# A change to a kernel

A Trainium2 kernel in Tile for eight cores. Each change is traced through the code before it is run; then its result is given, and at the end why.

## The inputs

From the reference program:

~~~python
D_MODEL = 1024
BATCH = 1
SEQ = 256
DEPTH = 1
CHUNK = 64
Q_BLOCK = 128
POOL_WINDOWS = (2, 4, 8, 16)
N_POOL_GROUPS = len(POOL_WINDOWS)
POOL_WIDTH = D_MODEL // 2
POOL_GROUP = POOL_WIDTH // N_POOL_GROUPS
N_HEADS = 4
HEAD_DIM = D_MODEL // 16
V_HEAD_DIM = 2 * HEAD_DIM
QK_WIDTH = N_HEADS * 2 * HEAD_DIM
ATTN_WIDTH = N_HEADS * V_HEAD_DIM
ROT_DIM = HEAD_DIM // 4
ROPE_THETA = 500000.0
N_BRANCHES = 2
IN_WIDTH = POOL_WIDTH + 2 * QK_WIDTH + ATTN_WIDTH + N_BRANCHES * D_MODEL
N_EXPERTS = 32
TOP_K = 4
D_EXPERT = D_MODEL
SWIGLU_LIMIT = 7.0
SWIGLU_ALPHA = 1.702
NORM_EPS = 1e-6
kernel_name = "hybrid_pool_diffattn_moe_block"
_drawn_inputs = setup_float32
def setup_float32(seed: int = 0) -> dict:
    key = jax.random.key(0)
    ks = jax.random.split(key, 26)
    f32 = jnp.float32
    nrm = lambda k, shape, sc: jax.random.normal(k, shape, f32) * sc
    L, D, E, F = DEPTH, D_MODEL, N_EXPERTS, D_EXPERT
    return {
        "x": nrm(ks[0], (BATCH, SEQ, D), 1.0),
        "mix_norm_g": 1.0 + nrm(ks[1], (L, D), 0.05),
        "w_in": nrm(ks[2], (L, D, IN_WIDTH), D ** -0.5),
        "b_branch_gate": nrm(ks[3], (L, N_BRANCHES * D), 0.02),
        "pool_w": nrm(ks[4], (L, N_POOL_GROUPS, POOL_GROUP, POOL_GROUP), POOL_GROUP ** -0.5),
        "pool_scale": 1.0 + nrm(ks[5], (L, POOL_WIDTH), 0.1),
        "pool_up": nrm(ks[6], (L, POOL_WIDTH, D), POOL_WIDTH ** -0.5),
        "q_norm_g": 1.0 + nrm(ks[7], (L, HEAD_DIM), 0.05),
        "k_norm_g": 1.0 + nrm(ks[8], (L, HEAD_DIM), 0.05),
        "lambda_q1": nrm(ks[9], (L, HEAD_DIM), 0.1),
        "lambda_k1": nrm(ks[10], (L, HEAD_DIM), 0.1),
        "lambda_q2": nrm(ks[11], (L, HEAD_DIM), 0.1),
        "lambda_k2": nrm(ks[12], (L, HEAD_DIM), 0.1),
        "subln_g": 1.0 + nrm(ks[13], (L, V_HEAD_DIM), 0.05),
        "attn_up": nrm(ks[14], (L, ATTN_WIDTH, D), ATTN_WIDTH ** -0.5),
        "w_out": nrm(ks[15], (L, D, D), D ** -0.5),
        "ffn_norm_g": 1.0 + nrm(ks[16], (L, D), 0.05),
        "router_w": nrm(ks[17], (L, D, E), D ** -0.5),
        "router_b": nrm(ks[18], (L, E), 0.01),
        "exp_w_gate": nrm(ks[19], (L, E, D, F), D ** -0.5),
        "exp_b_gate": nrm(ks[20], (L, E, F), 0.02),
        "exp_w_up": nrm(ks[21], (L, E, D, F), D ** -0.5),
        "exp_b_up": nrm(ks[22], (L, E, F), 0.02),
        "exp_w_down": nrm(ks[23], (L, E, F, D), F ** -0.5),
        "exp_b_down": nrm(ks[24], (L, E, D), 0.02),
    }
def setup_float32(seed=0):
    import zlib
    import numpy as np
    out = dict(_drawn_inputs(seed))
    spreads = {}
    factors = {'b_branch_gate': 3.16,
     'lambda_k1': 5.419,
     'exp_b_gate': 7.054,
     'exp_b_up': 8.0,
     'exp_b_down': 6.691}
    for name, (base, spread) in spreads.items():
        noise = np.random.default_rng([zlib.crc32(name.encode()), seed]).standard_normal(out[name].shape)
        drawn = base * np.exp(spread * noise) if base else spread * noise
        out[name] = __import__('jax').numpy.asarray(drawn.astype(out[name].dtype))
    for name, factor in factors.items():
        out[name] = (out[name] * factor).astype(out[name].dtype)
    return out
def setup_inputs():
    return {k: jnp.asarray(v).astype(jnp.bfloat16) for k, v in setup_float32(0).items()}
~~~

## The kernel

This version passes the check below. Parts that the changes do not touch are left out, as marked.

~~~python
import numpy as np
import ml_dtypes
import concourse.bass as bass
from concourse import mybir
BF = mybir.dt.bfloat16
F32 = mybir.dt.float32
ALU = mybir.AluOpType
ACTF = mybir.ActivationFunctionType
AX = mybir.AxisListType
ALL8 = ("core_a", "core_b", "hbm")
NE = 4
CAP = 64
THR = 64
EPS = 1e-6
DEPTH = 1 << 20
EARLY = 1 << 20
BLOCKS = ((0, 512), (512, 768), (768, 1024))
def input_shard_spec():
    return {
        "w_out": (None, ALL8[:2], None),
        "pool_up": (None, None, ALL8[:2]),
        "attn_up": (None, None, ALL8[:2]),
        "exp_w_gate": (None, ALL8, None, None),
        "exp_b_gate": (None, ALL8, None),
        "exp_w_up": (None, ALL8, None, None),
        "exp_b_up": (None, ALL8, None),
        "exp_w_down": (None, ALL8, None, None),
        "exp_b_down": (None, ALL8, None),
    }
def _tables():
    bf = ml_dtypes.bfloat16
    core = np.zeros((8, 128, 352), np.float32)
    tok = np.arange(256)
    for c in range(8):
        half = c % 2
        own = half * 128 + np.arange(128)
        w = (2, 4, 8, 16)[c // 2]
        d = own[None, :] - tok[:, None]
        a = ((d >= 0) & (d < w)) / np.minimum(own[None, :] + 1, w) - (d == 0)
        core[c, :, 0:256] = a.reshape(2, 128, 128).transpose(1, 0, 2).reshape(128, 256)
        core[c, :, 256 + half] = 1.0
        for j in range(8):
            core[c, j, 258 + j] = 1.0
        for k in range(2):
            core[c, 8 + 8 * half + 2 * (c // 2) + k, 266 + k] = 0.5
        core[c, 24 + c // 2, 268] = 1.0
        core[c, :, 269] = c % 4 in (1, 2)
        core[c, :, 270] = c % 4 in (0, 3)
        core[c, :, 271 + c // 4] = 1.0
        core[c, {1: 0, 2: 1}.get(c % 4, 2), 275] = 1.0
        core[c, 2 * half:2 * half + 2, 274] = 1.0
        for h in range(2):
            for i in range(16):
                core[c, 16 * c + i, 288 + 32 * h + 16 * h + i] = 1.0
    com = np.zeros((128, 320), np.float32)
    p = np.arange(128)
    com[:, 0:128] = np.eye(128)
    com[:, 128:256] = (p[:, None] < p[None, :])
    for h in range(2):
        com[:, 256 + 32 * h + 16 * h: 256 + 32 * h + 16 * h + 16] = (p[:, None] % 16 == np.arange(16)[None, :])
    rot = 16
    inv = 500000.0 ** (-np.arange(0, rot, 2, dtype=np.float32) / np.float32(rot))
    ang = np.arange(256, dtype=np.float32)[:, None] * inv[None, :].astype(np.float32)
    cs = np.concatenate([np.cos(ang), np.sin(ang)], 1).astype(np.float32)
    f = np.zeros((128, 208), np.float32)
    f[:, 64:128] = np.where(np.arange(CAP) < THR, np.arange(1, CAP + 1), -1)[None, :]
    f[:, 128:192] = np.arange(1, CAP + 1)[None, :]
    f[:, 0:32] = cs.reshape(2, 128, 16).transpose(1, 0, 2).reshape(128, 32)
    f[:, 192:208] = -f[:, [8, 9, 10, 11, 12, 13, 14, 15, 24, 25, 26, 27, 28, 29, 30, 31]]
    f[:, 32:64] = np.arange(32)[None, :]
    msk = np.zeros((4, 512), np.float32)
    for j in range(4):
        msk[j, 0:128] = (np.arange(128) // 64 == j % 2)
        msk[j, 128:384] = np.where(tok // 64 > j, -30000.0, 0.0)
    for j in range(4):
        msk[j, 384 + 32 * j:416 + 32 * j] = 1.0
    return core.astype(bf), com.astype(bf), f, msk.astype(bf)
def kernel(tc, ins, outs):
    nc = tc.nc
    out = outs[0]
    core_np, com_np, f_np, m_np = _tables()
    t_core = nc.inline_tensor(core_np, name="t_core")
    t_com = nc.inline_tensor(com_np, name="t_com")
    t_m = nc.inline_tensor(m_np, name="t_m")
    t_f = nc.inline_tensor(f_np, name="t_f")
    pid = nc.sync.partition_id()
    gp = [list(range(8))]
    from contextlib import ExitStack
    with ExitStack() as st:
        cp = st.enter_context(tc.sbuf_pool(name="const", bufs=1))
# ... lines 91 to 93 left out
        def bank(i, shape, dt=F32, name="pb"):
            return pp.tile(shape, dt, name=f"{name}", tag=f"bank{i}")
        every = rp.tile([128, 8, 128], BF, name="every")
        big = rp.tile([128, 2048], BF, name="big")
        rs1 = rp.tile([128, 2, 1024], BF, name="rs1")
        H2 = rp.tile([128, 4, 2, 256], BF, name="H2")
        comb4 = rp.tile([128, 2, 4], F32, name="comb4")
        blocks = BLOCKS
# ... lines 102 to 104 left out
        rs2 += [rp.tile([128, 2, hi - lo], BF, name=f"rs2_{lo}")[:] for lo, hi in blocks[1:]]
        outg += [rp.tile([128, (hi - lo) // 128, 256], BF, name=f"outg_{lo}")[:] for lo, hi in blocks[1:]]
# ... lines 107 to 111 left out
        ones = cp.tile([128, 128], BF, name="ones")
        nc.vector.memset(ones[:], 1.0)
        half_c = cp.tile([128, 8], F32, name="half_c")
        nc.vector.memset(half_c[:], -0.5)
        epsc = cp.tile([128, 1], F32, name="epsc")
        nc.vector.memset(epsc[:], EPS)
        tl = cp.tile([128, 1], F32, name="tl")
        nc.scalar.activation(tl[:], epsc[:], ACTF.Sqrt)
        xt = cp.tile([128, 2, 1024], BF, name="xt", tag="A4", bufs=1)
        xr = ins["x"][0].rearrange("(h p) d -> p h d", p=128)
        for h in range(2):
            nc.sync.dma_start(out=xt[:, h, :], in_=xr[:, h, :])
        com = cp.tile([128, 320], BF, name="com")
        nc.scalar.dma_start(out=com[:], in_=t_com[:, :])
        core = cp.tile([128, 352], BF, name="core")
        nc.sync.dma_start(out=core[:], in_=t_core[bass.ds(pid, 1), :, :].rearrange("o p f -> p (o f)"))
        rows = cp.tile([28, 128], BF, name="rows")
        nc.scalar.dma_start(out=rows[0:8, :], in_=ins["mix_norm_g"][0].rearrange("(a p) -> a p", p=128))
        nc.scalar.dma_start(out=rows[8:24, :], in_=ins["b_branch_gate"][0].rearrange("(a p) -> a p", p=128))
        nc.scalar.dma_start(out=rows[24:28, :], in_=ins["pool_scale"][0].rearrange("(a p) -> a p", p=128))
        rowg = cp.tile([3, 64], BF, name="rowg")
        rowb = cp.tile([8, 128], BF, name="rowb")
        nc.vector.memset(rowb[:], 0.0)
        ident = com[:, 0:128]
        Lst = com[:, 128:256]
        onesf = cp.tile([128, 128], F32, name="onesf")
        nc.vector.memset(onesf[:], 1.0)
        ebias = cp.tile([128, 2, NE, 128], BF, name="ebias")
        bd = cp.tile([128, 1024], BF, name="bd")
        nc.vector.memset(ebias[:], 0.0)
        nc.vector.memset(bd[:], 0.0)
        w_in = ins["w_in"][0].rearrange("(a p) f -> p a f", p=128)
        wx = cp.tile([128, 8, 256], BF, name="wx", tag="q4", bufs=3)
        nc.sync.dma_start(out=wx[:], in_=w_in[:, :, bass.ds((pid % 4) * 512 + (pid // 4) * 256, 256)])
        wg = cp.tile([128, 8, 256], BF, name="wg", tag="q4", bufs=3)
        nc.sync.dma_start(out=wg[:], in_=w_in[:, :, bass.ds((pid % 2) * 1024 + (pid // 2) * 256 + 2048, 256)])
        cf = cp.tile([128, 208], F32, name="cf")
        nc.gpsimd.dma_start(out=cf[:], in_=t_f[:, :])
        iota = cf[:, 64:128]
        msk = cp.tile([4, 512], BF, name="msk")
        nc.gpsimd.dma_start(out=msk[:], in_=t_m[:, :])
        nc.gpsimd.dma_start(out=rowg[0:1, :], in_=ins["q_norm_g"][:, :])
        nc.gpsimd.dma_start(out=rowg[1:2, :], in_=ins["k_norm_g"][:, :])
        nc.gpsimd.dma_start(out=rowg[2:3, :], in_=t_m[0:1, 0:64])
        nc.gpsimd.dma_start(out=rowb[0:1, :], in_=ins["subln_g"][:, :])
        for i, n in enumerate(("lambda_q1", "lambda_k1", "lambda_q2", "lambda_k2")):
            nc.gpsimd.dma_start(out=rowb[1 + i:2 + i, 0:64], in_=ins[n][:, :])
        pw = cp.tile([128, 128], BF, name="pw")
        nc.sync.dma_start(out=pw[:], in_=ins["pool_w"][0, bass.ds(pid // 2, 1)].rearrange("o c d -> c (o d)"))
        up = cp.tile([128, 4, 256], BF, name="up")
        pid_p = nc.gpsimd.partition_id()
        with tc.If(pid_p % 2 == 0) as branch:
            nc.gpsimd.dma_start(out=up[:], in_=ins["pool_up"][0].rearrange("(g p) c -> p g c", p=128))
        with branch.Else():
            nc.gpsimd.dma_start(out=up[:], in_=ins["attn_up"][0].rearrange("(g p) c -> p g c", p=128))
        wo = cp.tile([128, 2, 1024], BF, name="wo", tag="q4", bufs=3)
        nc.sync.dma_start(out=wo[:], in_=ins["w_out"][0].rearrange("(k p) d -> p k d", p=128))
        rw = cp.tile([128, 4, 2, 32], BF, name="rw")
        nc.sync.dma_start(out=rw[:].rearrange("p c j e -> p c (j e)"),
                          in_=ins["router_w"][0].rearrange("(c i j) e -> i c (j e)", c=4, j=2))
        hG = [wp.tile([128, 1, 1024], BF, name=f"hG{i}", tag=f"hG{i}", bufs=1) for i in range(2)]
        hG = [t[:, 0, 512 * j:512 * j + 512].rearrange("p (k t) -> p k t", k=2) for t in hG for j in range(2)]
        wtiles = {}
        wlast = {}
        dmas = []
        def load(key, shape, src):
            t = wp.tile(shape, BF, name="w_%s_%d_%d_%d" % key, tag="w", bufs=54)
            d = nc.sync.dma_start(out=t[:], in_=src)
            dmas.append((d.ins, shape[1] * shape[2] * 256))
            total = 0
            for prev, size in reversed(dmas):
                total += size
                if total > (DEPTH if len(dmas) > 40 else EARLY):
                    tc.add_manual_dep(d.ins, prev.name, mybir.DependencyInfo(
                        mybir.DependencyClass.Sync, mybir.DependencyReason.DATA), reason="weight queue depth")
                    break
            wtiles[key] = t
        for e in range(NE):
# ... lines 190 to 197 left out
            else:
                for b, (lo, hi) in enumerate(blocks):
                    cuts = range(0, 9, 1024 // (hi - lo))
                    for f0, f1 in zip(cuts, cuts[1:]):
                        key = ("d", e, f0, 1000 + lo)
                        load(key, [128, f1 - f0, hi - lo], src[:, f0:f1, lo:hi])
                        for f in range(f0, f1):
                            wlast[lo, f] = wtiles[key][:, f - f0, :]
        def wdown(e, f, lo):
            if e < NE - 1:
                return wtiles["d", e, f, 0][:, 0, :], 0
            return wlast[lo, f], lo
        def after(d, e):
            tc.add_manual_dep(d.ins, e.ins.name, mybir.DependencyInfo(
                mybir.DependencyClass.NoSync, mybir.DependencyReason.DATA), reason="order")
            return d
        def after_h(d):
            return after(d, hd)
        def warm(n, d, b=7):
            pd = bank(b, [128, 256], name="pd")
            for _ in range(n):
                last = nc.tensor.matmul(pd[:], ones[:], com[:, 0:256], start=True, stop=True)
                if d is not None:
                    after(last, d)
            return last
        pd0 = bank(7, [128, 128], name="pd0")
        for _ in range(22):
            nc.tensor.matmul(pd0[:], ones[:], ones[:], start=True, stop=True)
        junk = cp.tile([128, 1024], BF, name="junk")
        ss1 = cp.tile([128, 2], F32, name="ss1")
        r1 = cp.tile([128, 2], F32, name="r1")
        def rsqrt_of(dst, ss, n, scale):
            nc.vector.tensor_scalar(dst, ss, scale, EPS, ALU.mult, ALU.add)
            return nc.gpsimd.tensor_tensor(dst, dst, half_c[0:dst.shape[0], 0:n], ALU.pow)
        colsT = cp.tile([128, 11], F32, name="colsT")
        gm1 = cp.tile([128, 8], F32, name="gm1")
# ... lines 234 to 236 left out
        half_f = cp.tile([128, 8], F32, name="half_f")
        nc.vector.tensor_copy(half_f[:, 0:2], core[:, 256:258])
        nc.vector.tensor_copy(half_f[:, 2:8], core[:, 269:275])
        hT = [cp.tile([128, 2, 256], BF, name=f"hT{i}", tag=f"hx{i}", bufs=1) for i in range(4)]
# ... lines 241 to 246 left out
        s3 = cp.tile([3, 128], BF, name="s3")
        nc.vector.tensor_copy(s3[:], core[0:3, 275:276].to_broadcast([3, 128]))
        gq = bank(6, [128, 64], name="gq")
        after(nc.tensor.matmul(gq[:], s3[:], rowg[:], start=True, stop=True), ht)
        pc2 = bank(6, [128, 3], name="pc2")
        after(nc.tensor.matmul(pc2[:], rows[:], core[0:28, 266:269], start=True, stop=True), ht)
        nc.vector.tensor_copy(colsT[:, 8:11], pc2[:])
        cm = cp.tile([128, 2, 24], F32, name="cm")
        cf16 = cf[:, 0:32].rearrange("p (h k) -> p h k", h=2)
        nc.vector.tensor_scalar(cm[:, :, 0:8], cf16[:, :, 0:8], half_f[:, 2:3], half_f[:, 3:4], ALU.mult, ALU.add)
        nc.vector.tensor_scalar(cm[:, :, 8:16], cf16[:, :, 8:16], half_f[:, 2:3], None, ALU.mult)
        nc.vector.tensor_scalar(cm[:, :, 16:24], cf[:, 192:208].rearrange("p (h k) -> p h k", h=2), half_f[:, 2:3],
                                None, ALU.mult)
        G = cp.tile([128, 2, 4, 64], F32, name="G", tag="t2", bufs=5)
        SN = cp.tile([128, 2, 4, 16], F32, name="SN")
        gq4 = gq[:].unsqueeze(1).to_broadcast([128, 4, 64])
        for h in range(2):
            after_h(nc.vector.tensor_copy(G[:, h], gq4))
            cs, sn, ns = (cm[:, h, o:o + 8].unsqueeze(1).to_broadcast([128, 4, 8]) for o in (0, 8, 16))
            g1, g2 = gq4[:, :, 0:8], gq4[:, :, 8:16]
            nc.vector.tensor_tensor(G[:, h, :, 0:8], g1, cs, ALU.mult)
# ... lines 268 to 274 left out
        r1q = cp.tile([128, 2], F32, name="r1q")
        nc.vector.tensor_tensor(r1q[:], r1[:], r1[:], ALU.mult)
        nc.vector.tensor_scalar(r1q[:], r1q[:], 1.0 / 64, None, ALU.mult)
        diag = cp.tile([128, 2, 128], F32, name="diag", tag="diag", bufs=1)
        for h in range(2):
            nc.vector.tensor_scalar(diag[:, h, :], ident, r1[:, h:h + 1], None, ALU.mult)
        r1x = cp.tile([128, 2, 2], F32, name="r1x")
# ... lines 282 to 290 left out
        isel = cp.tile([128, 2, 128], BF, name="isel")
        for h in range(2):
            nc.vector.tensor_scalar(isel[:, h, :], ident, half_f[:, h:h + 1], None, ALU.mult)
        uind = cp.tile([4, 128], BF, name="uind")
        after_h(nc.vector.tensor_scalar(uind[:], msk[:, 0:128], half_f[0:4, 7:8], None, ALU.mult))
        qT = cp.tile([128, 2, 128], BF, name="qT")
        nc.vector.memset(qT[:], 0.0)
        sq = cp.tile([128, 8, 64], F32, name="sq", tag="t2", bufs=5)
        qk4 = prj[:].rearrange("p h (j d) -> p (h j) d", d=64)
        nc.scalar.activation(sq[:], qk4, ACTF.Square)
        ssq = cp.tile([128, 8], F32, name="ssq")
        qn = cp.tile([128, 8, 64], F32, name="qn", tag="t2", bufs=5)
        qr = cp.tile([128, 8, 64], BF, name="qr", tag="qr", bufs=1)
        rt = cp.tile([128, 8, 16], F32, name="rt")
# ... lines 305 to 319 left out
        snd = cp.tile([128, 2, 2, 2, 2, 128], BF, name="snd", tag="B4", bufs=1)
# ... lines 321 to 330 left out
        colsB = cp.tile([128, 8], F32, name="colsB")
# ... lines 332 to 334 left out
        lp = cp.tile([64, 2], F32, name="lp")
# ... lines 336 to 338 left out
        s0 = cp.tile([8, 128], BF, name="s0")
        nc.vector.tensor_copy(s0[:], ident[0:8, 0:1].to_broadcast([8, 128]))
        pgs = bank(5, [128, 128], name="pgs")
        after(nc.tensor.matmul(pgs[:], s0[:], rowb[:], start=True, stop=True), ht)
        gsub = cp.tile([128, 128], F32, name="gsub")
        after(nc.scalar.mul(gsub[:], pgs[:], 0.8), sc)
        le = cp.tile([128, 2], F32, name="le")
        after(nc.scalar.activation(le[:], pls[:], ACTF.Exp), sc)
        lam = cp.tile([128, 1], F32, name="lam")
        nc.vector.tensor_scalar(lam[:], le[:, 1:2], le[:, 0:1], -0.2, ALU.subtract, ALU.add)
        prb = bank(5, [128, 256], name="prb")
        nc.tensor.matmul(prb[:], onesf[:], diag[:].rearrange("p h t -> p (h t)"), start=True, stop=True)
        rB = cp.tile([128, 256], F32, name="rB", tag="rB", bufs=1)
# ... lines 352 to 361 left out
        kT = cp.tile([128, 256], BF, name="kT")
# ... lines 363 to 374 left out
        pT = cp.tile([128, 128], BF, name="pT")
# ... lines 376 to 378 left out
        mine = cp.tile([128, 4, 2, 128], BF, name="mine")
        nc.scalar.activation(mine[:, :, 0, :], pyg[:].unsqueeze(1).to_broadcast([128, 4, 128]), ACTF.Copy, scale=colsT[:, 10:11])
        mx = cp.tile([128, 2], F32, name="mx")
        nc.vector.reduce_max(mx[:], psc[:], AX.X)
        nmx = cp.tile([128, 2], F32, name="nmx")
        nc.vector.tensor_scalar(nmx[:], mx[:], -0.125, None, ALU.mult)
        ex = cp.tile([128, 2, 256], BF, name="ex", tag="t1", bufs=1)
        sm = cp.tile([128, 2], F32, name="sm")
        eT = cp.tile([128, 2, 256], BF, name="eT", tag="qr", bufs=1)
# ... lines 388 to 400 left out
        rs = cp.tile([128, 2], F32, name="rs")
        nc.vector.reciprocal(rs[:], sm[:])
        nc.vector.tensor_tensor(rs[:, 1:2], rs[:, 1:2], lam[:], ALU.mult)
        o1 = cp.tile([128, 128], F32, name="o1")
        nc.vector.tensor_scalar(o1[:], po[:, 0, :], rs[:, 0:1], None, ALU.mult)
        nc.vector.scalar_tensor_tensor(o1[:], po[:, 1, :], rs[:, 1:2], o1[:], ALU.mult, ALU.add)
        so = cp.tile([128, 1], F32, name="so")
        nc.scalar.activation(junk[:, 0:128], o1[:], ACTF.Square, accum_out=so[:])
        rsqrt_of(so[:], so[:], 1, 1.0 / 128)
        ob = cp.tile([128, 128], BF, name="ob")
# ... lines 411 to 418 left out
        rb = cp.tile([1, 32], BF, name="rb")
        after(nc.gpsimd.dma_start(out=rb[:], in_=ins["router_b"][:, :]), pow1)
        g2r = cp.tile([4, 256], BF, name="g2r")
        after(nc.gpsimd.dma_start(out=g2r[:], in_=ins["ffn_norm_g"][0].rearrange("(c f) -> c f", c=4)), pow1)
        after(nc.gpsimd.dma_start(out=ebias[0:8, 0], in_=ins["exp_b_gate"][0].rearrange("e (a p) -> a e p", p=128)), pow1)
        after(nc.gpsimd.dma_start(out=ebias[0:8, 1], in_=ins["exp_b_up"][0].rearrange("e (a p) -> a e p", p=128)), pow1)
        after(nc.gpsimd.dma_start(out=bd[0:NE, :], in_=ins["exp_b_down"][0]), pow1)
        blk = cp.tile([128, 8, 64], BF, name="blk")
# ... lines 427 to 433 left out
        th = cp.tile([128, 2, 256], F32, name="th", tag="t2", bufs=5)
# ... lines 435 to 439 left out
        mT = cp.tile([128, 2, 256], BF, name="mT")
# ... lines 441 to 446 left out
        part = cp.tile([128, 2, 1024], BF, name="part", tag="B4", bufs=1)
# ... lines 448 to 453 left out
        for i in range(4):
            h, n = divmod(i, 2)
            if n == 0:
                nc.vector.tensor_scalar(part[:, h, 512 * n:512 * n + 512], pxs[i][:], 0.5, None, ALU.mult)
            else:
                nc.scalar.mul(part[:, h, 512 * n:512 * n + 512], pxs[i][:], 0.5)
        cc.remote_dma_broadcast_einops(rs1[:], part[:], remote_sem=S_R1, rearrange="R (S p) h c -> S (R p) h c")
        px2 = bank(0, [128, 256], name="px2")
        for first in (True, False):
            for q in range(4):
                for h in range(2):
                    lhs = core[:, 288 + 32 * h:320 + 32 * h] if first else com[:, 256 + 32 * h:288 + 32 * h]
                    rhs = (xt if first else rs1)[:, h, 256 * q:256 * q + 256]
                    nc.tensor.matmul(px2[32 * q:32 * q + 32, :], lhs, rhs, start=first and h == 0,
                                     stop=not first and h == 1, skip_group_check=True)
            if first:
                pg2 = bank(1, [128, 256], name="pg2")
                nc.tensor.matmul(pg2[:], msk[:, 384:512], g2r[:], start=True, stop=True)
                g2b = cp.tile([128, 256], F32, name="g2b", tag="diag", bufs=1)
                after(nc.scalar.copy(g2b[:], pg2[:]), mo)
                sumq = cp.tile([128, 4, 32], F32, name="sumq")
# ... lines 475 to 478 left out
        s2 = cp.tile([128, 2], F32, name="s2")
        nc.scalar.activation(junk[:, 0:256], px2[:], ACTF.Square, accum_out=s2[:, 0:1])
        x2 = cp.tile([128, 256], F32, name="x2")
# ... lines 482 to 484 left out
        xg = cp.tile([128, 256], F32, name="xg", tag="rB", bufs=1)
# ... lines 486 to 488 left out
        h2 = cp.tile([128, 256], BF, name="h2")
# ... lines 490 to 492 left out
        h2l = cp.tile([128, 256], BF, name="h2l")
# ... lines 494 to 497 left out
        h2T = cp.tile([128, 4, 128], BF, name="h2T", tag="t1", bufs=1)
# ... lines 499 to 506 left out
        lg = cp.tile([32, 32], F32, name="lg")
        nc.vector.tensor_copy(lg[:], pl[:])
        m8 = cp.tile([32, 8], F32, name="m8")
        nc.vector.max(m8[:], lg[:])
        i8 = cp.tile([32, 8], mybir.dt.uint32, name="i8")
        nc.vector.max_index(i8[:], m8[:], lg[:])
        i4 = cp.tile([32, 4], F32, name="i4")
        nc.vector.tensor_copy(i4[:], i8[:, 0:4])
        nm = cp.tile([32, 1], F32, name="nm")
        nc.vector.tensor_scalar(nm[:], m8[:, 0:1], -1.0, None, ALU.mult)
        e4 = cp.tile([32, 4], F32, name="e4")
        se = cp.tile([32, 1], F32, name="se")
        nc.scalar.activation(e4[:], m8[:, 0:4], ACTF.Exp, bias=nm[:], accum_out=se[:])
        nc.vector.reciprocal(se[:], se[:])
        oh = cp.tile([32, 4, 32], F32, name="oh")
        nc.vector.tensor_tensor(oh[:], cf[0:32, 32:64].unsqueeze(1).to_broadcast([32, 4, 32]),
                                i4[:].unsqueeze(2).to_broadcast([32, 4, 32]), ALU.is_equal)
        nc.vector.tensor_tensor(oh[:], oh[:], e4[:].unsqueeze(2).to_broadcast([32, 4, 32]), ALU.mult)
        cb = cp.tile([32, 32], F32, name="cb")
        nc.vector.reduce_sum(cb[:], oh[:].rearrange("p k e -> p e k"), AX.X)
        nc.vector.tensor_scalar(cb[:], cb[:], se[:], None, ALU.mult)
        cc.remote_dma_broadcast_einops(comb4[:], cb[:], remote_sem=S_C, rearrange="R (h p) (S e) -> S (R p) h e",
# ... lines 529 to 531 left out
        sel = cp.tile([128, 2, 4], BF, name="sel")
        nc.vector.tensor_scalar(sel[:], comb4[:], 0.0, None, ALU.is_gt)
        ppos = bank(0, [128, 2, 4], name="ppos")
        nc.tensor.matmul(ppos[:, 0, :], Lst, sel[:, 0, :], start=True, stop=True)
        nc.tensor.matmul(ppos[:, 1, :], ones[:], sel[:, 0, :], start=True, stop=False)
        nc.tensor.matmul(ppos[:, 1, :], Lst, sel[:, 1, :], start=False, stop=True)
        pcnt = bank(3, [128, 4], name="pcnt")
        for h in range(2):
            nc.tensor.matmul(pcnt[:], ones[:], sel[:, h, :], start=h == 0, stop=h == 1)
        nover = cp.tile([128, 8], F32, name="nover")
        over = cp.tile([128, 4, 4], F32, name="over")
        for k in range(4):
            nc.vector.tensor_scalar(over[:, :, k], pcnt[:], float(THR + CAP * k), None, ALU.is_gt)
        nc.vector.reduce_sum(nover[:, 0:4], over[:], AX.X)
        nc.vector.reduce_sum(nover[:, 4:5], over[:].rearrange("p e k -> p (e k)"), AX.X)
        nover_i = cp.tile([128, 8], mybir.dt.int32, name="nover_i")
        nc.vector.tensor_copy(nover_i[:, 0:5], nover[:, 0:5])
        slot = cp.tile([128, 8], F32, name="slot")
        nc.vector.scalar_tensor_tensor(slot[:], ppos[:].rearrange("p h e -> p (h e)"), 1.0,
                                       sel[:].rearrange("p h e -> p (h e)"), ALU.add, ALU.mult)
        P = cp.tile([128, 2, 4 * CAP], BF, name="P")
# ... lines 553 to 557 left out
        cw = cp.tile([128, 8], F32, name="cw")
        nc.vector.tensor_scalar(cw[:], comb4[:].rearrange("p h e -> p (h e)"), 0.5, None, ALU.mult)
        Pw = cp.tile([128, 2, 4 * CAP], BF, name="Pw")
        cpad = cp.tile([128, 2, 128], BF, name="cpad")
        nc.vector.memset(cpad[:], 0.0)
        XT = []
        def gather(e):
            px = bank(2 + e, [128, 8, CAP], name=f"pxt{e}")
            x_ = cp.tile([128, 8, CAP], BF, name=f"XT{e}", tag=f"hx{e}", bufs=1)
# ... lines 567 to 578 left out
        def gate_up(e, bias, wpiece, xs):
# ... lines 580 to 592 left out
            a_ = cp.tile([128, 8, CAP], BF, name="ae", tag="ae", bufs=2)
            swiglu(pg_[:], pu_[:], a_[:].rearrange("p f s -> p (f s)"), 128)
            return a_
        def swiglu(pg_, pu_, dst, n):
            g = cp.tile([n, 512], F32, name="ge", tag="q4", bufs=3)
            nc.vector.tensor_scalar(g[:], pg_, 7.0, None, ALU.min)
            t = cp.tile([n, 512], F32, name="te", tag="q4", bufs=3)
            nc.scalar.activation(t[:], g[:], ACTF.Tanh, scale=0.851)
            u = cp.tile([n, 512], F32, name="ue", tag="q4", bufs=3)
            nc.vector.tensor_scalar(u[:], pu_, 7.0, -7.0, ALU.min, ALU.max)
            nc.vector.scalar_tensor_tensor(t[:], t[:], 1.0, g[:], ALU.add, ALU.mult)
            nc.vector.scalar_tensor_tensor(dst, u[:], 1.0, t[:], ALU.add, ALU.mult)
        part2 = [cp.tile([128, 2, hi - lo], BF, name=f"part2_{lo}", tag=("A4", "hx0", "hx1")[i], bufs=1) for i, (lo, hi) in enumerate(blocks)]
        fin = [cp.tile([128, 256], BF, name=f"fin_{lo}") for lo, hi in blocks]
        orr = out[0].rearrange("(h p) d -> p h d", p=128)
        def overflow():
            total = nc.values_load(nover_i[0:1, 4:5], min_val=0, max_val=16)
            with tc.If(total > 0):
                with tc.For_i(0, NE, 1) as e:
                    rest = cp.tile([128, 2], F32, name="rest")
                    nc.vector.tensor_scalar(rest[:], slot[:].rearrange("p (h e) -> p h e", h=2)[:, :, bass.ds(e, 1)]
                                            .rearrange("p h o -> p (h o)"), float(-THR), None, ALU.add)
                    we = cp.tile([128, 2], F32, name="we")
                    nc.vector.tensor_copy(we[:], cw[:].rearrange("p (h e) -> p h e", h=2)[:, :, bass.ds(e, 1)]
                                          .rearrange("p h o -> p (h o)"))
                    eb = [cp.tile([1, 1024], BF, name=f"eb{j}", tag="t2", bufs=5) for j in range(2)]
                    for j, k in enumerate(("exp_b_gate", "exp_b_up")):
                        nc.gpsimd.dma_start(out=eb[j][:], in_=ins[k][0, bass.ds(e, 1), :])
                    n_e = nc.values_load(nover_i[0:1, bass.ds(e, 1)], min_val=0, max_val=4)
                    with tc.For_i(0, n_e, 1):
                        Po = cp.tile([128, 2, CAP], BF, name="Po")
                        Pwo = cp.tile([128, 2, CAP], BF, name="Pwo")
                        for h in range(2):
                            nc.vector.tensor_scalar(Po[:, h, :], cf[:, 128:192], rest[:, h:h + 1], None, ALU.is_equal)
                            nc.vector.tensor_scalar(Pwo[:, h, :], Po[:, h, :], we[:, h:h + 1], None, ALU.mult)
                        nc.vector.tensor_scalar(rest[:], rest[:], float(-CAP), None, ALU.add)
                        pxo = bank(2, [128, 8, CAP], name="pxo")
                        for a in range(8):
                            for h in range(2):
                                nc.tensor.matmul(pxo[:, a, :], H2[:, a // 2, h, 128 * (a % 2):128 * (a % 2) + 128], Po[:, h, :],
                                                 start=h == 0, stop=h == 1)
                        XO = cp.tile([128, 8, CAP], BF, name="XO", tag="hx0", bufs=1)
# ... lines 635 to 639 left out
                        PTo = cp.tile([128, 256], BF, name="PTo", tag="qr", bufs=1)
                        nc.vector.tensor_copy(PTo[:], pto[:])
                        def piece(k, q):
                            t = cp.tile([128, 2, 1024], BF, name="wo_piece", tag="A4" if q % 2 == 0 else "B4", bufs=1)
                            nc.gpsimd.dma_start(out=t[:], in_=ins[k][0, bass.ds(e, 1), 256 * q:256 * q + 256, :]
                                                .rearrange("o (a p) f -> p (o a) f", p=128))
                            return t
# ... lines 647 to 658 left out
                        as_ = cp.tile([64, 1024], BF, name="as_", tag="t2", bufs=5)
# ... lines 660 to 664 left out
                        ao = cp.tile([128, 8, CAP], BF, name="ao", tag="ae", bufs=2)
# ... lines 666 to 674 left out
                        yo = cp.tile([128, 1024], BF, name="yo", tag="t2", bufs=5)
# ... lines 676 to 682 left out
        flip = [0]
        def evac(dst, src):
            flip[0] ^= 1
            if flip[0]:
                nc.vector.tensor_copy(dst, src)
            else:
                nc.scalar.copy(dst, src)
        def tables():
# ... lines 691 to 705 left out
            PwT = cp.tile([128, 4, 256], BF, name="PwT")
            for i in range(2):
                nc.vector.tensor_copy(PwT[:, 2 * i:2 * i + 1 + i, :], pwt[i][:, 0:1 + i])
            combT = cp.tile([128, 256], BF, name="combT")
# ... lines 710 to 716 left out
        for e in range(NE):
# ... lines 718 to 726 left out
            y = cp.tile([128, 1024], BF, name="y", tag="t2", bufs=5)
# ... lines 728 to 730 left out
            for q in range(8 if e == 1 else 4):
                for n in range(2):
                    lo, hi = 512 * n, 512 * n + 512
                    for i in range(2):
# ... lines 735 to 740 left out
                        nc.tensor.matmul(yb[n][64 * i:64 * i + 64, :], act[:, 2 * q + i, :], w[:, lo:hi],
                                         start=q == 0, stop=q == 3, skip_group_check=True)
            for n in range(2):
                evac(y[:, 512 * n:512 * n + 512], yb[n][:])
            for n in range(2):
                for h in range(2):
                    nc.tensor.matmul(acc[h][n][:], PwT[:, e if e > 1 else 0, 128 * h:128 * h + 128],
                                     y[:, 512 * n:512 * n + 512], start=False, stop=False, skip_group_check=True)
        prev = None
        free, hold_banks = iter((2, 3, 0, 1)), iter((0, 1))
        for b, (lo, hi) in enumerate(blocks):
            n, w_ = lo // 512, hi - lo
            cols = slice(lo - 512 * n, hi - 512 * n)
            quarters = [(c, bank(next(free), [128, 256], name=f"yl{c}")) for c in range(lo, hi, 256)]
            for q in range(4):
                for c, yq in quarters:
                    for i in range(2):
                        w, off = wdown(e, 2 * q + i, lo)
                        mm = nc.tensor.matmul(yq[64 * i:64 * i + 64, :], act[:, 2 * q + i, :], w[:, c - lo:c - lo + 256],
                                              start=q == 0, stop=q == 3, skip_group_check=True)
                        if prev is not None:
                            after(mm, prev)
            if b < 2:
                hold = next(hold_banks)
                warm(3, mm, hold)
            for j, (c, yq) in enumerate(quarters):
                if j == 0:
                    nc.scalar.copy(y[:, c:c + 256], yq[:])
                else:
                    nc.vector.tensor_copy(y[:, c:c + 256], yq[:])
            for h in range(2):
                prev = after(nc.tensor.matmul(acc[h][n][:, cols], PwT[:, e, 128 * h:128 * h + 128], y[:, lo:hi],
                                              start=False, stop=True, skip_group_check=True), mm)
            nc.scalar.copy(part2[b][:, 0, :], acc[0][n][:, cols])
            nc.vector.tensor_copy(part2[b][:, 1, :], acc[1][n][:, cols])
            cc.remote_dma_broadcast_einops(rs2[b], part2[b][:], remote_sem=sems2[b][0],
                                           rearrange="R (S p) h c -> S (R p) h c")
        for b, (blo, bhi) in enumerate(blocks):
            s_r, s_o = sems2[b]
            cc.wait_inc(s_r, 16, acquire=[rs2[b]])
            q0, q1 = blo // 256, bhi // 256
            rows_ = slice(32 * q0, 32 * q1)
            pf = bank(2 + b % 2, [128, 256], name=f"pf{b}")
            for q in range(q0, q1):
                for h in range(2):
                    sm_ = nc.tensor.matmul(pf[32 * q:32 * q + 32, :], com[:, 256 + 32 * h:288 + 32 * h],
                                     rs2[b][:, h, 256 * q - blo:256 * q - blo + 256], start=h == 0, stop=h == 1,
                                     skip_group_check=True)
                    after(sm_, prev)
            nc.vector.tensor_tensor(fin[b][rows_, :], pf[rows_, :], x2[rows_, :], ALU.add)
            cc.remote_dma_broadcast_einops(outg[b], fin[b][rows_, :], remote_sem=s_o, repeat="R (g p) c -> S (R p) g c", sizes={"p": 16})
            cc.wait_inc(s_o, 16, acquire=[outg[b]])
            for q in range(q0, q1):
                nc.sync.dma_start(out=orr[:, :, 256 * q:256 * q + 256], in_=outg[b][:, 2 * (q - q0):2 * (q - q0) + 2, :])
~~~

## The check

Each version is built for the chip and then run in the instruction-level simulator with its race detector on. The run must end, and the outputs must be finite and agree with the reference within bounds. A version can fail by a data race, a semaphore race, a deadlock, NaN or inf, wrong values, a read of memory that it has not written, or a refusal by the build. The simulator fills memory that was never written with NaN and refuses most reads of bytes that still belong to an earlier tile. Tile gives a tile its slot at its first write; tiles of one tag take their slots in the order in which the code first writes them, while other ready work may be reordered; a deadlock over slots is found when the kernel is built.

## Change 1, to the kernel above

~~~diff
--- before.py
+++ after.py
@@ -52,37 +52,33 @@
         for h in range(2):
             for i in range(16):
                 core[c, 16 * c + i, 288 + 32 * h + 16 * h + i] = 1.0
-    com = np.zeros((128, 320), np.float32)
+    com = np.zeros((128, 192), np.float32)
     p = np.arange(128)
     com[:, 0:128] = np.eye(128)
-    com[:, 128:256] = (p[:, None] < p[None, :])
     for h in range(2):
-        com[:, 256 + 32 * h + 16 * h: 256 + 32 * h + 16 * h + 16] = (p[:, None] % 16 == np.arange(16)[None, :])
+        com[:, 128 + 32 * h + 16 * h: 128 + 32 * h + 16 * h + 16] = (p[:, None] % 16 == np.arange(16)[None, :])
     rot = 16
     inv = 500000.0 ** (-np.arange(0, rot, 2, dtype=np.float32) / np.float32(rot))
     ang = np.arange(256, dtype=np.float32)[:, None] * inv[None, :].astype(np.float32)
     cs = np.concatenate([np.cos(ang), np.sin(ang)], 1).astype(np.float32)
-    f = np.zeros((128, 208), np.float32)
-    f[:, 64:128] = np.where(np.arange(CAP) < THR, np.arange(1, CAP + 1), -1)[None, :]
-    f[:, 128:192] = np.arange(1, CAP + 1)[None, :]
+    f = np.zeros((128, 48), np.float32)
     f[:, 0:32] = cs.reshape(2, 128, 16).transpose(1, 0, 2).reshape(128, 32)
-    f[:, 192:208] = -f[:, [8, 9, 10, 11, 12, 13, 14, 15, 24, 25, 26, 27, 28, 29, 30, 31]]
-    f[:, 32:64] = np.arange(32)[None, :]
+    f[:, 32:48] = -f[:, [8, 9, 10, 11, 12, 13, 14, 15, 24, 25, 26, 27, 28, 29, 30, 31]]
+    com = np.concatenate([com.astype(bf), f.view(bf)], 1)
     msk = np.zeros((4, 512), np.float32)
     for j in range(4):
         msk[j, 0:128] = (np.arange(128) // 64 == j % 2)
         msk[j, 128:384] = np.where(tok // 64 > j, -30000.0, 0.0)
     for j in range(4):
         msk[j, 384 + 32 * j:416 + 32 * j] = 1.0
-    return core.astype(bf), com.astype(bf), f, msk.astype(bf)
+    return core.astype(bf), com, msk.astype(bf)
 def kernel(tc, ins, outs):
     nc = tc.nc
     out = outs[0]
-    core_np, com_np, f_np, m_np = _tables()
+    core_np, com_np, m_np = _tables()
     t_core = nc.inline_tensor(core_np, name="t_core")
     t_com = nc.inline_tensor(com_np, name="t_com")
     t_m = nc.inline_tensor(m_np, name="t_m")
-    t_f = nc.inline_tensor(f_np, name="t_f")
     pid = nc.sync.partition_id()
     gp = [list(range(8))]
     from contextlib import ExitStack
@@ -121,7 +117,7 @@
         xr = ins["x"][0].rearrange("(h p) d -> p h d", p=128)
         for h in range(2):
             nc.sync.dma_start(out=xt[:, h, :], in_=xr[:, h, :])
-        com = cp.tile([128, 320], BF, name="com")
+        com = cp.tile([128, 288], BF, name="com")
         nc.scalar.dma_start(out=com[:], in_=t_com[:, :])
         core = cp.tile([128, 352], BF, name="core")
         nc.sync.dma_start(out=core[:], in_=t_core[bass.ds(pid, 1), :, :].rearrange("o p f -> p (o f)"))
@@ -129,11 +125,13 @@
         nc.scalar.dma_start(out=rows[0:8, :], in_=ins["mix_norm_g"][0].rearrange("(a p) -> a p", p=128))
         nc.scalar.dma_start(out=rows[8:24, :], in_=ins["b_branch_gate"][0].rearrange("(a p) -> a p", p=128))
         nc.scalar.dma_start(out=rows[24:28, :], in_=ins["pool_scale"][0].rearrange("(a p) -> a p", p=128))
+        rw = cp.tile([128, 4, 2, 32], BF, name="rw")
+        nc.scalar.dma_start(out=rw[:].rearrange("p c j e -> p c (j e)"),
+                          in_=ins["router_w"][0].rearrange("(c i j) e -> i c (j e)", c=4, j=2))
         rowg = cp.tile([3, 64], BF, name="rowg")
         rowb = cp.tile([8, 128], BF, name="rowb")
         nc.vector.memset(rowb[:], 0.0)
         ident = com[:, 0:128]
-        Lst = com[:, 128:256]
         onesf = cp.tile([128, 128], F32, name="onesf")
         nc.vector.memset(onesf[:], 1.0)
         ebias = cp.tile([128, 2, NE, 128], BF, name="ebias")
@@ -145,9 +143,7 @@
         nc.sync.dma_start(out=wx[:], in_=w_in[:, :, bass.ds((pid % 4) * 512 + (pid // 4) * 256, 256)])
         wg = cp.tile([128, 8, 256], BF, name="wg", tag="q4", bufs=3)
         nc.sync.dma_start(out=wg[:], in_=w_in[:, :, bass.ds((pid % 2) * 1024 + (pid // 2) * 256 + 2048, 256)])
-        cf = cp.tile([128, 208], F32, name="cf")
-        nc.gpsimd.dma_start(out=cf[:], in_=t_f[:, :])
-        iota = cf[:, 64:128]
+        cf = com[:, 192:288].bitcast(F32)
         msk = cp.tile([4, 512], BF, name="msk")
         nc.gpsimd.dma_start(out=msk[:], in_=t_m[:, :])
         nc.gpsimd.dma_start(out=rowg[0:1, :], in_=ins["q_norm_g"][:, :])
@@ -155,7 +151,7 @@
         nc.gpsimd.dma_start(out=rowg[2:3, :], in_=t_m[0:1, 0:64])
         nc.gpsimd.dma_start(out=rowb[0:1, :], in_=ins["subln_g"][:, :])
         for i, n in enumerate(("lambda_q1", "lambda_k1", "lambda_q2", "lambda_k2")):
-            nc.gpsimd.dma_start(out=rowb[1 + i:2 + i, 0:64], in_=ins[n][:, :])
+            last_row = nc.gpsimd.dma_start(out=rowb[1 + i:2 + i, 0:64], in_=ins[n][:, :])
         pw = cp.tile([128, 128], BF, name="pw")
         nc.sync.dma_start(out=pw[:], in_=ins["pool_w"][0, bass.ds(pid // 2, 1)].rearrange("o c d -> c (o d)"))
         up = cp.tile([128, 4, 256], BF, name="up")
@@ -166,9 +162,6 @@
             nc.gpsimd.dma_start(out=up[:], in_=ins["attn_up"][0].rearrange("(g p) c -> p g c", p=128))
         wo = cp.tile([128, 2, 1024], BF, name="wo", tag="q4", bufs=3)
         nc.sync.dma_start(out=wo[:], in_=ins["w_out"][0].rearrange("(k p) d -> p k d", p=128))
-        rw = cp.tile([128, 4, 2, 32], BF, name="rw")
-        nc.sync.dma_start(out=rw[:].rearrange("p c j e -> p c (j e)"),
-                          in_=ins["router_w"][0].rearrange("(c i j) e -> i c (j e)", c=4, j=2))
         hG = [wp.tile([128, 1, 1024], BF, name=f"hG{i}", tag=f"hG{i}", bufs=1) for i in range(2)]
         hG = [t[:, 0, 512 * j:512 * j + 512].rearrange("p (k t) -> p k t", k=2) for t in hG for j in range(2)]
         wtiles = {}
@@ -255,7 +248,7 @@
         cf16 = cf[:, 0:32].rearrange("p (h k) -> p h k", h=2)
         nc.vector.tensor_scalar(cm[:, :, 0:8], cf16[:, :, 0:8], half_f[:, 2:3], half_f[:, 3:4], ALU.mult, ALU.add)
         nc.vector.tensor_scalar(cm[:, :, 8:16], cf16[:, :, 8:16], half_f[:, 2:3], None, ALU.mult)
-        nc.vector.tensor_scalar(cm[:, :, 16:24], cf[:, 192:208].rearrange("p (h k) -> p h k", h=2), half_f[:, 2:3],
+        nc.vector.tensor_scalar(cm[:, :, 16:24], cf[:, 32:48].rearrange("p (h k) -> p h k", h=2), half_f[:, 2:3],
                                 None, ALU.mult)
         G = cp.tile([128, 2, 4, 64], F32, name="G", tag="t2", bufs=5)
         SN = cp.tile([128, 2, 4, 16], F32, name="SN")
@@ -342,6 +335,19 @@
         after(nc.tensor.matmul(pgs[:], s0[:], rowb[:], start=True, stop=True), ht)
         gsub = cp.tile([128, 128], F32, name="gsub")
         after(nc.scalar.mul(gsub[:], pgs[:], 0.8), sc)
+        cnt_i = cp.tile([128, 192], mybir.dt.int32, name="cnt_i", tag="ex0", bufs=1)
+        after(nc.gpsimd.iota(cnt_i[:, 0:128], pattern=[[1, 128]], base=0, channel_multiplier=-1), last_row)
+        nc.gpsimd.iota(cnt_i[:, 128:192], pattern=[[1, 64]], base=1, channel_multiplier=0)
+        Lst = cp.tile([128, 128], BF, name="Lst")
+        after(nc.vector.tensor_scalar(Lst[:], cnt_i[:, 0:128], 0.0, None, ALU.is_gt), sv)
+        count = cp.tile([128, 64], F32, name="count")
+        after(nc.vector.tensor_copy(count[:], cnt_i[:, 128:192]), sv)
+        iota = count[:]
+        if THR < CAP:
+            first = cp.tile([128, 64], F32, name="first")
+            nc.vector.tensor_copy(first[:], count[:])
+            nc.vector.memset(first[:, THR:], -1.0)
+            iota = first[:]
         le = cp.tile([128, 2], F32, name="le")
         after(nc.scalar.activation(le[:], pls[:], ACTF.Exp), sc)
         lam = cp.tile([128, 1], F32, name="lam")
@@ -462,7 +468,7 @@
         for first in (True, False):
             for q in range(4):
                 for h in range(2):
-                    lhs = core[:, 288 + 32 * h:320 + 32 * h] if first else com[:, 256 + 32 * h:288 + 32 * h]
+                    lhs = core[:, 288 + 32 * h:320 + 32 * h] if first else com[:, 128 + 32 * h:160 + 32 * h]
                     rhs = (xt if first else rs1)[:, h, 256 * q:256 * q + 256]
                     nc.tensor.matmul(px2[32 * q:32 * q + 32, :], lhs, rhs, start=first and h == 0,
                                      stop=not first and h == 1, skip_group_check=True)
@@ -511,7 +517,7 @@
         i8 = cp.tile([32, 8], mybir.dt.uint32, name="i8")
         nc.vector.max_index(i8[:], m8[:], lg[:])
         i4 = cp.tile([32, 4], F32, name="i4")
-        nc.vector.tensor_copy(i4[:], i8[:, 0:4])
+        nc.vector.tensor_scalar(i4[:], i8[:, 0:4], 1.0, None, ALU.add)
         nm = cp.tile([32, 1], F32, name="nm")
         nc.vector.tensor_scalar(nm[:], m8[:, 0:1], -1.0, None, ALU.mult)
         e4 = cp.tile([32, 4], F32, name="e4")
@@ -519,7 +525,7 @@
         nc.scalar.activation(e4[:], m8[:, 0:4], ACTF.Exp, bias=nm[:], accum_out=se[:])
         nc.vector.reciprocal(se[:], se[:])
         oh = cp.tile([32, 4, 32], F32, name="oh")
-        nc.vector.tensor_tensor(oh[:], cf[0:32, 32:64].unsqueeze(1).to_broadcast([32, 4, 32]),
+        nc.vector.tensor_tensor(oh[:], count[0:32, 0:32].unsqueeze(1).to_broadcast([32, 4, 32]),
                                 i4[:].unsqueeze(2).to_broadcast([32, 4, 32]), ALU.is_equal)
         nc.vector.tensor_tensor(oh[:], oh[:], e4[:].unsqueeze(2).to_broadcast([32, 4, 32]), ALU.mult)
         cb = cp.tile([32, 32], F32, name="cb")
@@ -532,9 +538,9 @@
         sel = cp.tile([128, 2, 4], BF, name="sel")
         nc.vector.tensor_scalar(sel[:], comb4[:], 0.0, None, ALU.is_gt)
         ppos = bank(0, [128, 2, 4], name="ppos")
-        nc.tensor.matmul(ppos[:, 0, :], Lst, sel[:, 0, :], start=True, stop=True)
+        nc.tensor.matmul(ppos[:, 0, :], Lst[:], sel[:, 0, :], start=True, stop=True)
         nc.tensor.matmul(ppos[:, 1, :], ones[:], sel[:, 0, :], start=True, stop=False)
-        nc.tensor.matmul(ppos[:, 1, :], Lst, sel[:, 1, :], start=False, stop=True)
+        nc.tensor.matmul(ppos[:, 1, :], Lst[:], sel[:, 1, :], start=False, stop=True)
         pcnt = bank(3, [128, 4], name="pcnt")
         for h in range(2):
             nc.tensor.matmul(pcnt[:], ones[:], sel[:, h, :], start=h == 0, stop=h == 1)
@@ -623,7 +629,7 @@
                         Po = cp.tile([128, 2, CAP], BF, name="Po")
                         Pwo = cp.tile([128, 2, CAP], BF, name="Pwo")
                         for h in range(2):
-                            nc.vector.tensor_scalar(Po[:, h, :], cf[:, 128:192], rest[:, h:h + 1], None, ALU.is_equal)
+                            nc.vector.tensor_scalar(Po[:, h, :], count[:], rest[:, h:h + 1], None, ALU.is_equal)
                             nc.vector.tensor_scalar(Pwo[:, h, :], Po[:, h, :], we[:, h:h + 1], None, ALU.mult)
                         nc.vector.tensor_scalar(rest[:], rest[:], float(-CAP), None, ALU.add)
                         pxo = bank(2, [128, 8, CAP], name="pxo")
@@ -746,35 +752,47 @@
                 for h in range(2):
                     nc.tensor.matmul(acc[h][n][:], PwT[:, e if e > 1 else 0, 128 * h:128 * h + 128],
                                      y[:, 512 * n:512 * n + 512], start=False, stop=False, skip_group_check=True)
+        free = iter((2, 3, 0, 1))
+        quarters = [[(c, bank(next(free), [128, 256], name=f"yl{c}")) for c in range(lo, hi, 256)] for lo, hi in blocks]
         prev = None
-        free, hold_banks = iter((2, 3, 0, 1)), iter((0, 1))
-        for b, (lo, hi) in enumerate(blocks):
-            n, w_ = lo // 512, hi - lo
+        def order(d):
+            nonlocal prev
+            if prev is not None:
+                after(d, prev)
+            prev = d
+        def down(b, q0, q1):
+            lo = blocks[b][0]
+            ds = []
+            for q in range(q0, q1):
+                for c, yq in quarters[b]:
+                    for i in range(2):
+                        w = wdown(e, 2 * q + i, lo)[0]
+                        order(nc.tensor.matmul(yq[64 * i:64 * i + 64, :], act[:, 2 * q + i, :], w[:, c - lo:c - lo + 256],
+                                               start=q == 0, stop=q == 3, skip_group_check=True))
+        def scatter(b):
+            lo, hi = blocks[b]
+            n = lo // 512
             cols = slice(lo - 512 * n, hi - 512 * n)
-            quarters = [(c, bank(next(free), [128, 256], name=f"yl{c}")) for c in range(lo, hi, 256)]
-            for q in range(4):
-                for c, yq in quarters:
-                    for i in range(2):
-                        w, off = wdown(e, 2 * q + i, lo)
-                        mm = nc.tensor.matmul(yq[64 * i:64 * i + 64, :], act[:, 2 * q + i, :], w[:, c - lo:c - lo + 256],
-                                              start=q == 0, stop=q == 3, skip_group_check=True)
-                        if prev is not None:
-                            after(mm, prev)
-            if b < 2:
-                hold = next(hold_banks)
-                warm(3, mm, hold)
-            for j, (c, yq) in enumerate(quarters):
+            for j, (c, yq) in enumerate(quarters[b]):
                 if j == 0:
                     nc.scalar.copy(y[:, c:c + 256], yq[:])
                 else:
                     nc.vector.tensor_copy(y[:, c:c + 256], yq[:])
             for h in range(2):
-                prev = after(nc.tensor.matmul(acc[h][n][:, cols], PwT[:, e, 128 * h:128 * h + 128], y[:, lo:hi],
-                                              start=False, stop=True, skip_group_check=True), mm)
+                order(nc.tensor.matmul(acc[h][n][:, cols], PwT[:, e, 128 * h:128 * h + 128], y[:, lo:hi],
+                                       start=False, stop=True, skip_group_check=True))
             nc.scalar.copy(part2[b][:, 0, :], acc[0][n][:, cols])
             nc.vector.tensor_copy(part2[b][:, 1, :], acc[1][n][:, cols])
             cc.remote_dma_broadcast_einops(rs2[b], part2[b][:], remote_sem=sems2[b][0],
                                            rearrange="R (S p) h c -> S (R p) h c")
+        down(0, 0, 4)
+        warm(3, prev, 0)
+        scatter(0)
+        down(1, 0, 4)
+        down(2, 0, 2)
+        scatter(1)
+        down(2, 2, 4)
+        scatter(2)
         for b, (blo, bhi) in enumerate(blocks):
             s_r, s_o = sems2[b]
             cc.wait_inc(s_r, 16, acquire=[rs2[b]])
@@ -783,7 +801,7 @@
             pf = bank(2 + b % 2, [128, 256], name=f"pf{b}")
             for q in range(q0, q1):
                 for h in range(2):
-                    sm_ = nc.tensor.matmul(pf[32 * q:32 * q + 32, :], com[:, 256 + 32 * h:288 + 32 * h],
+                    sm_ = nc.tensor.matmul(pf[32 * q:32 * q + 32, :], com[:, 128 + 32 * h:160 + 32 * h],
                                      rs2[b][:, h, 256 * q - blo:256 * q - blo + 256], start=h == 0, stop=h == 1,
                                      skip_group_check=True)
                     after(sm_, prev)
~~~

### Trace

1. The diff, in order.
 - `_tables`: `com` shrinks to 192 bf16 columns, dropping the triangle and moving the mod-16 selector to 128:192. `f` shrinks to 48 fp32 and is appended as `f.view(bf)`; `t_f` goes.
 - `com` tile is [128, 288]; the `rw` load moves to the scalar queue; the `Lst` slice goes.
 - `cf` becomes `com[:, 192:288].bitcast(F32)`; `last_row` names the last lambda DMA.
 - `cm` reads `cf[:, 32:48]`.
 - New `cnt_i` (tag `ex0`), `Lst`, `count`, and optionally `first`.
 - Selector slices become `com[:, 128 + 32 * h:160 + 32 * h]`; `i4` gains 1; `oh` compares with `count`; `Po` compares with `count[:]`.
 - The last down projection is split into `down`/`scatter`; its banks 2, 3, 0, 1 are named at once, and one `warm` remains, on bank 0.

2. Packed table size. `f` is [128, 48] fp32, so its bf16 view is 96 columns, and 192 + 96 = 288, the tile's width. The view starts at byte 384, a multiple of 4, which meets the element alignment that the Trainium skill asks of an fp32 operand. The DMA copies bf16 to bf16, so no cast changes the bits. `cf[:, 0:32]` holds the cos/sin pairs and `cf[:, 32:48]` the negated sines picked from columns 8:16 and 24:32 of `f`, as the old 192:208 did. The rotary reads keep their values.

3. Selector. For h = 0 the ones sit at 128:144 inside slice 128:160; for h = 1 at 128 + 32 + 16 = 176:192 inside 160:192. Both printed uses, `px2` and `pf`, were moved. The slices end at 192, before the packed floats.

4. Who else reads `com` by column? `ident = com[:, 0:128]` is unchanged. `warm` still has `nc.tensor.matmul(pd[:], ones[:], com[:, 0:256], start=True, stop=True)`. Before, columns 0:256 were identity and triangle, all 0 or 1. Now they are identity 0:128, selector 128:192, and 192:256, the bf16 halves of 32 fp32 cosines and sines. Could such a half be a bad number? An fp32 value seen as two bf16 words gives a sane upper word, while its lower word holds the low 16 mantissa bits. Such a word is inf or NaN when its bits 7 to 14 are all ones, about one pattern in 256.

5. Count for step 4. Columns 192:256 carry 32 fp32 per partition over 128 partitions, so 4096 low words. The values are cos and sin of 256 angles times 8 frequencies, with rounded mantissas. Only a few are exact, such as cos 0 = 1.0 and sin 0 = 0, whose low words are zero. For instance sin 1 is 0x3F576AA4, whose low word 0x6AA4 has exponent 0xD5: finite, but of order 1e26. About 4096 / 256 = 16 low words with exponent 0xFF are expected, and having none has odds near e^-16. The operand therefore holds inf or NaN, practically for certain, and the table is constant, so every core and schedule has the same ones.

6. Where does it go? With `ones` stationary, column j of `pd` is the sum over all partitions of column j, so every partition of an affected column becomes inf or NaN. The printed call `warm(3, prev, 0)` runs this on bank 0 after `down(0, 0, 4)`. Other calls may be in left-out lines. `pd` is never evacuated. The next tile there, `yl512`, opens with `start=q == 0`; the Trainium skill's PSUM page has the first matmul clear the written bits and overwrite, so the NaN does not enter `yl512`. The outputs stay clean of it, but a non-finite operand and result do occur on the way.

7. Generated constants. `iota` with `channel_multiplier=-1` gives f - p, and `is_gt` 0.0 gives p < f, the old triangle. The second gives 1..64 on every partition. THR = CAP = 64, so `first` is not built and `iota` is 1..64, as before. The int32 values are far below 2^24, so the VectorE conversion is exact. GpSimd writes SBUF only. `cnt_i` is written before both reads. Tag `ex0` and the anchor `sv` have other uses only in left-out lines, if any, so nothing is settled against them.

8. Router. `max_index` gives 0..31; `i4` adds 1, and `count[0:32, 0:32]` is 1..32, so the one-hot is unchanged. `rw` is written by the scalar queue's DMA before its use, with Tile's dependency following the tile.

9. Slot order. `quarters` calls `bank(0)` for `yl512` before `warm` calls it for `pd`. Slots go at first write: `pd` is written in `warm(3, prev, 0)`, `yl512` later in `down(1, 0, 4)`, and `pd` has no reader. Does the NoSync chain contradict that? `order` makes `down(1)` follow scatter 0's matmuls, which follow `down(0)`; `warm` also follows `down(0)`. No cycle.

10. Interleaving. The PE sequence is block 0 q0..3, scatter 0, block 1 q0..3, block 2 q0..1, scatter 1, block 2 q2..3, scatter 2. Block 2's group stays open in bank 1; scatter 1 writes `acc[h][1]` only, and no intervening start touches a quarter bank. Inside bank 1, i = 0 and i = 1 write partitions 0:64 and 64:128, separate quadrants. `acc[h][1]` is read for block 1 before scatter 2 adds columns 256:512; Tile's bank tracking orders that. `wdown(...)[0]` with `c - lo` indexes the block tile as before: for block 2, c = lo = 768 gives 0:256.

11. Weighing. Constants, routing, selector slices, slots and accumulation groups hold. The one access left pointing at old columns is `com[:, 0:256]` in `warm`: it streams raw fp32 halves through TensorE as bf16, giving inf/NaN in PSUM on every schedule. The output would survive it, so a pass remains only if non-finite values in discarded results go unnoticed. The check counts NaN on the way as a failure, so the forecast is E.

Verdict before the run: it produces NaN or inf (chance of passing: 14 in 100).

### Result

The version produced NaN or inf.

~~~text
concourse.bass_interp.WorkerFailure: Worker process crashed during simulation: 1 (exit code 1), 2 (exit code 1), 3 (exit code 1), 4 (exit code 1), 5 (exit code 1), 6 (exit code 1), 7 (exit code 1), 8 (exit code 1)
Worker 1 raised bass_rust.NonfiniteError: t_com has 338 nan elements, 0.9168836805555556%
(The other workers' errors are in this exception's `raised`, and on stderr.)
~~~

## Trying a fix

The message names the table `t_com`: 338 NaN of 128 x 288 = 36864 elements, the printed 0.9169 percent. So the refusal comes where the table is read as bf16, likely at the load into `com`, ahead of the `warm` matmul that steps 4 to 6 suspect. The changed line `com = np.concatenate([com.astype(bf), f.view(bf)], 1)` sets it off: each fp32 becomes two bf16 words, and a cosine just below 1, such as 0x3F7FFFCE, has the low word 0xFFCE, a NaN. Slow rotary angles give many of these. A repair can move the floats as fp32 and keep bf16 readers off them. Packing the 0/1 columns as fp32 pairs keeps one table and one load. The same slip in `warm`, which reads `com[:, 0:256]`, is cured by stopping at 192.

~~~diff
--- before.py
+++ after.py
@@ -65,5 +65,5 @@
     f[:, 0:32] = cs.reshape(2, 128, 16).transpose(1, 0, 2).reshape(128, 32)
     f[:, 32:48] = -f[:, [8, 9, 10, 11, 12, 13, 14, 15, 24, 25, 26, 27, 28, 29, 30, 31]]
-    com = np.concatenate([com.astype(bf), f.view(bf)], 1)
+    com = np.concatenate([com.astype(bf).view(np.float32), f], 1)
     msk = np.zeros((4, 512), np.float32)
     for j in range(4):
@@ -119,5 +119,5 @@
             nc.sync.dma_start(out=xt[:, h, :], in_=xr[:, h, :])
         com = cp.tile([128, 288], BF, name="com")
-        nc.scalar.dma_start(out=com[:], in_=t_com[:, :])
+        nc.scalar.dma_start(out=com[:].bitcast(F32), in_=t_com[:, :])
         core = cp.tile([128, 352], BF, name="core")
         nc.sync.dma_start(out=core[:], in_=t_core[bass.ds(pid, 1), :, :].rearrange("o p f -> p (o f)"))
@@ -208,7 +208,7 @@
             return after(d, hd)
         def warm(n, d, b=7):
-            pd = bank(b, [128, 256], name="pd")
+            pd = bank(b, [128, 192], name="pd")
             for _ in range(n):
-                last = nc.tensor.matmul(pd[:], ones[:], com[:, 0:256], start=True, stop=True)
+                last = nc.tensor.matmul(pd[:], ones[:], com[:, 0:192], start=True, stop=True)
                 if d is not None:
                     after(last, d)
~~~

The table becomes [128, 144] fp32: 96 words of paired 0/1 bf16 values, all finite as fp32, then 48 real floats. The load fills the same 576 bytes per partition without a cast, and `warm` stays within the finite 192 columns. New risks are the bitcast on a DMA destination and the subnormal words made by a 1 beside a 0, which a plain copy should keep. A left-out bf16 read past column 192, or a fault hidden so far, remains possible. Chance of passing: 80 in 100.

The patched version passed the check.

The run confirms that the fp32 table and the narrower `warm` read pass together; the patched version was not run on a chip. The table's bytes, the load's size and what `cf` reads stay as they were, so for the table the patch only quiets the check. In `warm` it removes the bf16 read of the packed floats and gives up 64 of the 256 filler columns. No run tested that hunk alone, so its need is not proven.

## Why change 1 failed

The message counts NaN in the inline table `t_com` under its declared type, bf16. The run does not show whether the test falls on the table itself or on the load that reads it, since both had that type before the patch and both are fp32 after it. Before the change, `t_f` held the cosines and sines as fp32 and `com` held only 0 and 1, so both tables were finite under their own types. No run shows whether the `warm` read alone would fail.

On a chip only the checker objects: the DMA moves bits, `cf` reads them as fp32, and `pd` is never read, its bank's next group starting by overwriting.

The trace in hindsight. The forecast was right, and steps 4 and 5 decided it: some low fp32 words read as bf16 are NaN. The trace met them at the wrong place first: step 11 puts the failure at "giving inf/NaN in PSUM", while the message names the table itself. Step 11 is therefore false in making a pass hang on whether non-finite values in discarded results go unnoticed: the table is refused whatever `warm` does. Step 5's "About 4096 / 256 = 16" covers only columns 192:256; all 48 floats give 128 × 48 / 256 = 24 for random words, far fewer than the run found. Step 5 is false in treating the low words as random: the slow frequencies give many cosines just below 1, and those from 1 - 2^-24 down to 1 - 127 × 2^-24 have low words 0xFFFF down to 0xFF81, all of them NaN as bf16. Step 2 is true in "The rotary reads keep their values", but it does not ask how the table reads under its declared type. Doubts on `ex0` and `sv` are settled for the simulator, as the patched version leaves them and passes.

To carry over. When fp32 constants are packed into a bf16 inline table, check the table's raw halves for NaN patterns under the dtype of each view through which it is read, and every read of old column ranges that now covers them.
